# A change to a kernel

A Trainium2 kernel in raw Bass. Each change is traced through the code before it is run; then its result is given, and at the end why.

## The inputs

From the reference program:

~~~python
D_MODEL = 1024
BATCH = 1
SEQ = 256
DEPTH = 2
D_FF = 4 * D_MODEL
NORM_EPS = 1e-6
N_EVEN = (DEPTH + 1) // 2
N_ODD = DEPTH // 2
GDN_HEADS = 8
GDN_HEAD_DIM = 64
GDN_WIDTH = GDN_HEADS * GDN_HEAD_DIM
GDN_CONV = 4
GDN_CHUNK = 64
SC_WIDTH = D_MODEL - GDN_WIDTH
SC_CONV = 3
EVEN_IN = 4 * GDN_WIDTH + 2 * GDN_HEADS + 3 * SC_WIDTH
NSA_HEADS = 16
NSA_HEAD_DIM = D_MODEL // NSA_HEADS
NSA_KV_GROUPS = 4
NSA_HPG = NSA_HEADS // NSA_KV_GROUPS
NSA_KV_WIDTH = NSA_KV_GROUPS * NSA_HEAD_DIM
CMP_BLOCK = 32
CMP_STRIDE = 16
CMP_HIDDEN = 256
SEL_BLOCK = 64
N_SELECT = 16
WINDOW = 512
Q_BLOCK = 128
ODD_IN = NSA_HEADS * NSA_HEAD_DIM + 6 * NSA_KV_WIDTH + 3 * NSA_HEADS
ROPE_THETA = 500000.0
ROPE_DIM = NSA_HEAD_DIM // 4
N_A = DEPTH // 2
N_B = DEPTH - N_A
D_FF_2 = ((8 * D_MODEL // 3 + 127) // 128) * 128
FFN_RES_SCALE = 0.5
D_A = 2 * D_MODEL
CHUNK = 128
SGU_GROUPS = 8
SGU_GROUP_DIM = D_A // SGU_GROUPS
SB_HEADS = 16
SB_HEAD_DIM = D_MODEL // SB_HEADS
SB_KV_HEADS = 4
def setup_inputs(seed=0):
    out = dict(first_inputs(seed))
    for name, value in second_inputs(seed + 1).items():
        if name != "x":
            out[name + "_2"] = value
    return out
def setup_inputs(seed=0):
    import zlib
    import numpy as np
    out = dict(_drawn_inputs(seed))
    spreads = {}
    factors = {'mix_norm': 3.625,
     'mlp_norm': 12.65,
     'final_norm': 4.569,
     'ev_o_norm': 41.98,
     'od_cmp_pos': 17.961,
     'ffn_norm_2': 3.967,
     'mix_norm_2': 4.007,
     'a_ln_g_2': 35.484,
     'a_ln_b_2': 34.894,
     'a_b_s_2': 4.92,
     'kv_norm_2': 21.305,
     'final_norm_2': 8.404}
    for name, (base, spread) in spreads.items():
        noise = np.random.default_rng([zlib.crc32(name.encode()), seed]).standard_normal(out[name].shape)
        drawn = base * np.exp(spread * noise) if base else spread * noise
        out[name] = jnp.asarray(drawn.astype(out[name].dtype))
    for name, factor in factors.items():
        out[name] = (out[name] * factor).astype(out[name].dtype)
    return out
~~~

## The kernel

This version passes the check below. Parts that the changes do not touch are left out, as marked.

~~~python
from contextlib import ExitStack
import concourse.bass as bass
from concourse import mybir
F32 = mybir.dt.float32
F32R = mybir.dt.float32r
ACT = mybir.ActivationFunctionType
ALU = mybir.AluOpType
AXX = mybir.AxisListType.X
P = 128
T = 256
TT = T // P
D = 1024
DK = D // P
NB = 512
PK = 4
PANEL = PK * NB
# ... lines 17 to 19 left out
EPS = 1e-6
# ... lines 21 to 43 left out
        self.panel, self.block = panel, block
def lay_out_products(layers):
    owner = {"ev": "mix0", "od": "mix1"}
    out, panel, block = {}, 0, 0
# ... lines 48 to 78 left out
    for level in range(1, 7):
        half = 1 << (level - 1)
# ... lines 81 to 103 left out
def build(nc, dram, layers=LAYERS):
    prod, panels = lay_out_products(layers)
# ... lines 106 to 138 left out
    with ExitStack() as ctx:
# ... lines 140 to 156 left out
        w_hi = sb("w_hi", [P, 2, PANEL], F32R)
        w_lo = sb("w_lo", [P, 2, PANEL], F32R)
        x_sb = sb("x_sb", [P, TT, D])
        h_both = sb("h_both", [P, 2, DK, T], F32R)
        h_hi, h_lo = h_both[:, 0, :, :], h_both[:, 1, :, :]
# ... lines 162 to 206 left out
        gd_kz = view("gd_kz", [P, TT, NB], 74 * KB)
# ... lines 208 to 210 left out
        gd_sq = view("gd_sq", [P, TT, NB], 88 * KB)
# ... lines 212 to 215 left out
        gd_o = view("gd_o", [P, TT, NB], 8 * KB)
# ... lines 217 to 227 left out
        gd_qss = view("gd_qss", [P, 2, TT, 8], par_at + 1920)
        gd_gc = view("gd_gc", [P, T], 88 * KB)
        gd_ro = view("gd_ro", [P, TT, 3, 8], par_at + 2048)
# ... lines 231 to 271 left out
        ps = ctx.enter_context(nc.psum_tensor("ps", [P, 8, NB], F32))
        acc = [[ps[:, 2 * b + t, :] for t in range(TT)] for b in range(2)]
# ... lines 274 to 280 left out
        hi_ready = sem("hi_ready")
        lo_ready = sem("lo_ready")
        w_used = sem("w_used")
# ... lines 284 to 334 left out
        gd_ybl = sem("gd_ybl")
# ... lines 336 to 346 left out
        gd_kvs = sem("gd_kvs")
# ... lines 348 to 365 left out
        gd_wts = sem("gd_wts")
# ... lines 367 to 374 left out
        gd_of = sem("gd_of")
        gd_oq = sem("gd_oq")
        gd_or = sem("gd_or")
        gd_on = sem("gd_on")
        gd_zn = sem("gd_zn")
# ... lines 380 to 441 left out
        if "mix0" in layers:
            read["ev_in"], read["ev_out"] = (gd_in, 0, TT), (x_ready, at["mix0"][1], TT)
# ... lines 444 to 451 left out
        block = ctx.enter_context(nc.Block())
        mixers = [a for a in layers if a in ("mix0", "mix1", "sb")]
# ... lines 454 to 460 left out
        def y_banks(layer, tt=0):
            before = sum(TT * (1 if a == "mix0" else 2) for a in mixers[:mixers.index(layer)])
            return before + tt * (1 if layer == "mix0" else 2)
# ... lines 464 to 469 left out
                return 4 + par
            return 7 if par and u in (0, 1, 5, 7, 8, 9) else 6
        def parts_until(u):
            return sum(ns_parts[:u + 1])
# ... lines 474 to 480 stand in the diff
        def _(sp):
            def load(slot, panel, wait_lo):
                if wait_lo is not None:
                    sp.wait_ge(lo_ready, wait_lo)
# ... lines 485 to 493 left out
            for q in range(2, min(RING, panels)):
# ... lines 495 to 497 left out
            turns = (panels - RING) // RING
# ... lines 499 to 502 left out
            for q in range(RING + RING * max(turns, 0), panels):
                load(q % RING, q, 2 * (q - RING) + 2)
            for half in range(2):
                cols = slice(half * NB, (half + 1) * NB)
# ... lines 507 to 512 left out
        def _(pe):
            def multiply(q, b, bs, i, j, a_hi, a_lo, k_at=0, halves=(0, 1)):
                panel = q.panel + q.per * b + j
                slot = (q.panel + q.per * bs + j) % 2
                nk = min(PK, q.kt - PK * j)
# ... lines 518 to 520 left out
                for s in halves:
# ... lines 522 to 528 left out
                    pe.wait_ge(hi_ready, 2 * panel + s + 1)
                    for kk in range(s * half, (s + 1) * half):
                        k = PK * j + kk
                        hi = w_hi[:, slot, kk * NB:(kk + 1) * NB]
# ... lines 533 to 536 left out
                    pe.wait_ge(lo_ready, 2 * panel + s + 1)
                    for kk in range(s * half, (s + 1) * half):
                        k = PK * j + kk
                        lo = w_lo[:, slot, kk * NB:(kk + 1) * NB]
# ... lines 541 to 544 left out
                if 1 in halves:
                    done.then_inc(w_used, 1)
            def multiply_turned(q, b, bs, halves=(0, 1)):
# ... lines 548 to 550 left out
                for s in halves:
# ... lines 552 to 558 left out
                    pe.wait_ge(hi_ready, 2 * panel + s + 1)
# ... lines 560 to 563 left out
                for s in halves:
                    pe.wait_ge(lo_ready, 2 * panel + s + 1)
# ... lines 566 to 569 left out
                if 1 in halves:
                    done.then_inc(w_used, 1)
            def multiply_by_tile(q, b, first_j, a_hi, a_lo):
                bank = acc[(q.block + b) % 2]
                for tt in range(TT):
                    rows = slice(tt * P, (tt + 1) * P)
                    for j in range(first_j, q.per):
# ... lines 577 to 579 left out
                        for s in range(2):
                            if tt == 0:
                                pe.wait_ge(hi_ready, 2 * panel + s + 1)
                            for kk in range(s * half, (s + 1) * half):
                                hi = w_hi[:, panel % 2, kk * NB:(kk + 1) * NB]
                                pe.matmul(bank[tt], a_hi[:, PK * j + kk, rows], hi, start=False, stop=False)
                                pe.matmul(bank[tt], a_lo[:, PK * j + kk, rows], hi, start=False, stop=False)
                            if tt == 0:
                                pe.wait_ge(lo_ready, 2 * panel + s + 1)
                            for kk in range(s * half, (s + 1) * half):
                                lo = w_lo[:, panel % 2, kk * NB:(kk + 1) * NB]
                                done = pe.matmul(bank[tt], a_hi[:, PK * j + kk, rows], lo, start=False,
                                                 stop=(PK * j + kk == q.kt - 1))
                        if tt == 1:
                            done.then_inc(w_used, 1)
# ... lines 595 to 647 left out
            def hidden_layer(layer, f_count):
# ... lines 649 to 665 left out
                for b in range(down.blocks):
                    for j in range(down.per):
                        if b == 0:
                            pe.wait_ge(t_lo, t0 + min(PK * (j + 1), down.kt) // f_count)
# ... lines 670 to 688 left out
            def out_product(layer, q):
                for b in range(q.blocks):
                    for j in range(q.per):
                        if b == 1 and j == 1 and early_norm(layer):
                            norm_batch(early_norm(layer), 0)
                        if b == 0:
                            pe.wait_ge(y_lo, y_banks(layer, TT) - (1 if j == 0 and layer != "mix0" else 0))
                        multiply(q, b, b, 0, j, h_hi, h_lo)
            def transpose_y(layer, tt, src, tiles=8, bank=4):
                n = y_before(layer) + tt
                pe.wait_ge(y_tm, n + 1)
                for f in range(tiles):
                    done = pe.transpose(ps[:, bank + f // 4, f % 4 * P:(f % 4 + 1) * P],
                                        src[:, f * P:(f + 1) * P], ident)
                done.then_inc(y_tps, 1)
            def spatial_gating():
                q, out = prod["sgu_in"], prod["sgu_out"]
                t0 = at["sgu"][0] + 2
                def mix(pair):
                    if pair == 2:
                        pe.wait_ge(sgu_in, TT * q.blocks)
                    elif pair:
                        pe.wait_ge(sgu_s, TT * pair)
# ... lines 712 to 741 left out
            def out_part(layer, out, i, s, parts=(0, 1)):
# ... lines 743 to 745 left out
                pe.wait_ge(hi_ready, 2 * panel + s + 1)
                for kk in parts:
                    k = 2 * i + kk
                    hi = w_hi[:, panel % 2, (2 * s + kk) * NB:(2 * s + kk + 1) * NB]
# ... lines 750 to 754 left out
                pe.wait_ge(lo_ready, 2 * panel + s + 1)
                for kk in parts:
                    k = 2 * i + kk
                    lo = w_lo[:, panel % 2, (2 * s + kk) * NB:(2 * s + kk + 1) * NB]
# ... lines 759 to 762 left out
                if 1 in parts:
                    if s == 1:
                        done.then_inc(w_used, 1)
# ... lines 766 to 869 left out
            def delta_rule():
                q, out = prod["ev_in"], prod["ev_out"]
                tiles = ((0, 0), (1, 1), (0, 1), (1, 0))
                def half(c):
                    return slice(64 * c, 64 * c + 64)
                def block_t(n):
                    pe.wait_ge(gd_in, TT * (n + 1))
                    if n == 0:
                        pe.wait_ge(t_lo, at["mix0"][0] + 2)
# ... lines 879 to 952 left out
                def value_solutions(tt):
# ... lines 954 to 957 left out
                    for u in range(8):
                        par, pair = u // 4, u % 4
                        h, at_col = 2 * pair + par, (4 * tt + pair) * 64
                        for c in range(2):
                            done = pe.matmul(ps[half(c), 6 + par, at_col:at_col + 64], gd_xt[half(c), tt, u, :],
                                             gd_v[half(c), tt, h * 64:(h + 1) * 64], start=(tt == 0 and pair == 0), stop=True,
                                             skip_group_check=True)
                    done.then_inc(gd_up, 1)
                def key_solutions(tt):
                    pe.wait_ge(gd_iv, TT * 5)
                    for pair in range(4):
                        at_col = (4 * tt + pair) * 64
                        for c, par in tiles:
                            h = 2 * pair + par
                            done = pe.matmul(ps[half(par), 4 + c, at_col:at_col + 64], gd_kg[half(c), tt, h * 64:(h + 1) * 64],
                                             gd_xt[half(c), tt, 4 * par + pair, :], start=(tt == 0 and pair == 0), stop=True,
                                             skip_group_check=True)
                    done.then_inc(gd_wp, 1)
                def from_state(n):
                    tt, c = n // 2, n % 2
                    if n:
                        pe.wait_ge(gd_st, n)
                        pe.wait_ge(gd_wts, tt + 1)
                        for pair in range(4):
                            for par in range(2):
                                at_col = (4 * tt + pair) * 64
                                done = pe.matmul(ps[half(c), 6 + par, at_col:at_col + 64], gd_wt[half(par), tt, c, pair, :],
                                                 gd_s[half(par), pair, :], start=False, stop=True, skip_group_check=True)
# ... lines 986 to 990 left out
                    for pair in range(4):
                        for par in range(2):
                            at_col = (4 * tt + pair) * 64
                            toks = slice(tt * P + 64 * c, tt * P + 64 * c + 64)
                            done = pe.matmul(ps[half(c), 2 + par, at_col:at_col + 64], gd_c[half(par), 4 + pair, toks],
                                             gd_s[half(par), pair, :], start=(tt == 0 and pair == 0), stop=True, skip_group_check=True)
                    done.then_inc(gd_qs, 1)
                def from_values(n):
                    tt, c = n // 2, n % 2
# ... lines 1000 to 1008 stand in the diff
                    for u in range(8):
                        h = 2 * (u % 4) + u // 4
# ... lines 1011 to 1016 stand in the diff
                    for s in halves:
                        pe.wait_ge(hi_ready, 2 * panel + s + 1)
                        for kk in (2 * s, 2 * s + 1):
                            k = PK * j + kk
                            hi = w_hi[:, panel % 2, kk * NB:(kk + 1) * NB]
                            for tt in range(TT):
                                rows = slice(tt * P, (tt + 1) * P)
                                bank = acc[(out.block + b) % 2][tt]
                                pe.matmul(bank, h_hi[:, k, rows], hi, start=(k == 0), stop=False)
                                pe.matmul(bank, h_lo[:, k, rows], hi, start=False, stop=False)
                        pe.wait_ge(lo_ready, 2 * panel + s + 1)
                        for kk in (2 * s, 2 * s + 1):
                            k = PK * j + kk
                            lo = w_lo[:, panel % 2, kk * NB:(kk + 1) * NB]
                            for tt in range(TT):
                                rows = slice(tt * P, (tt + 1) * P)
                                bank = acc[(out.block + b) % 2][tt]
                                done = pe.matmul(bank, h_hi[:, k, rows], lo, start=False, stop=(k == DK - 1))
                    if 1 in halves:
                        done.then_inc(w_used, 1)
                enter("mix0", q)
# ... lines 1038 to 1078 left out
                for level in range(2, 7):
                    for tt in range(TT):
                        level_p(level, tt)
                    for tt in range(TT):
                        level_x(level, tt)
                value_solutions(0)
                value_solutions(1)
                key_solutions(0)
# ... lines 1087 to 1104 stand in the diff
                if early_norm("mix0"):
                    norm_batch(early_norm("mix0"), 0)
                out_panel(3, (1,))
            def sparse_attention():
                q, out = prod["od_in"], prod["od_out"]
                spare = acc[(q.block + 3) % 2], acc[(q.block + 4) % 2]
# ... lines 1111 to 1349 left out
        def _(act):
            act.preload_act_table_set("silu_and_others")
            def split(q, b, bs, i, j, halves=(0, 1)):
                static = q.panel + q.per * bs + j
                panel = q.panel + q.per * b + j
                half = min(PK, q.kt - PK * j) // 2 * NB
                if static == 0 and halves == (0,):
                    act.wait_ge(raw_first, 16)
                elif 0 in halves or static == 0:
                    act.wait_ge(raw_full[static % RING], 16 * (static // RING + 1) + 16 * i)
                    if static >= 2:
                        act.wait_ge(w_used, panel - 1)
                for s in halves:
                    part = slice(s * half, (s + 1) * half)
                    act.activation(w_hi[:, static % 2, part], raw[:, static % RING, part],
                                   ACT.Copy).then_inc(hi_ready, 1)
# ... lines 1366 to 1442 left out
            def hidden_layer(layer, f_count):
# ... lines 1444 to 1450 left out
                def low_part(b, bs):
                    bank = 2 * ((up.block + bs) % 2)
                    act.wait_ge(w_used, up.panel + b + 1)
# ... lines 1454 to 1532 left out
            def copy_block(q, dst, done_sem, func=ACT.Copy):
                def evacuate(b):
                    act.wait_ge(w_used, q.panel + q.per * (b + 1))
# ... lines 1536 to 1545 left out
            def next_norm(layer, panels_used):
                if early_norm(layer):
                    act.wait_ge(w_used, panels_used)
# ... lines 1549 to 1556 left out
            def spatial_gating():
# ... lines 1558 to 1560 left out
                def evacuate(b):
                    act.wait_ge(w_used, q.panel + q.per * (b + 1))
# ... lines 1563 to 1593 left out
            def split_part(out, i, s):
                panel = out.panel + i
                act.wait_ge(raw_full[panel % RING], 16 * (panel // RING + 1))
                act.wait_ge(w_used, panel - 1)
                part = slice(2 * s * NB, 2 * (s + 1) * NB)
                act.activation(w_hi[:, panel % 2, part], raw[:, panel % RING, part], ACT.Copy).then_inc(hi_ready, 1)
# ... lines 1600 to 1603 left out
            def stick_breaking():
# ... lines 1605 to 1634 left out
                def weights(u):
# ... lines 1636 to 1676 left out
            def delta_rule():
                q, out = prod["ev_in"], prod["ev_out"]
                def evacuate(b):
                    act.wait_ge(w_used, q.panel + q.per * (b + 1))
                    if 0 < b < 6:
                        act.wait_ge(gd_tp, b)
                    for tt in range(TT):
                        dst, func = (tm[:, tt, :], ACT.Copy) if b < 6 else (gd_z[:, tt, :], ACT.Silu)
                        act.activation(dst, acc[(q.block + b) % 2][tt], func, scale=rstd[:, tt:tt + 1]).then_inc(gd_in, 1)
# ... lines 1686 to 1709 left out
                def squares(src, tt):
                    act.activation(gd_sq[:, tt, :], src, ACT.Square).then_inc(gd_tks, 1)
# ... lines 1712 to 1759 left out
                split(q, 6, 6, 0, 1)
                store(5)
                for n in range(10):
                    act.wait_ge(gd_pp, n + 1)
# ... lines 1764 to 1778 stand in the diff
                split(out, 1, 1, 0, 0)
                store_y("mix0", 0, tiles=4, bank=6, k_at=4)
                store_y("mix0", 1, tiles=4, bank=7, k_at=4)
                split(out, 1, 1, 0, 1)
                next_norm("mix0", out.panel + 3)
            def sparse_attention():
                q, out = prod["od_in"], prod["od_out"]
                spare = 2 * ((q.block + 3) % 2), 2 * ((q.block + 4) % 2)
                def evacuate(b):
                    act.wait_ge(w_used, q.panel + q.per * (b + 1))
                    for tt in range(TT):
                        src = acc[(q.block + b) % 2][tt]
# ... lines 1791 to 1943 left out
        def _(dve):
            def split(q, b, bs, i, j, halves=(0, 1)):
                static = q.panel + q.per * bs + j
                panel = q.panel + q.per * b + j
                half = min(PK, q.kt - PK * j) // 2 * NB
                for s in halves:
                    part = slice(s * half, (s + 1) * half)
                    dve.wait_ge(hi_ready, 2 * panel + s + 1)
                    dve.tensor_tensor(w_lo[:, static % 2, part], raw[:, static % RING, part],
                                      w_hi[:, static % 2, part].bitcast(F32), ALU.subtract).then_inc(lo_ready, 1)
# ... lines 1954 to 1968 left out
            def residual():
# ... lines 1970 to 1977 left out
                elif q.name == "ev_out" and b == 0:
                    dve.wait_ge(w_used, q.panel + 3)
                else:
                    dve.wait_ge(w_used, q.panel + q.per * (b + 1))
# ... lines 1982 to 1984 left out
                for tt in range(TT):
                    cols = x_sb[:, tt, b * NB:(b + 1) * NB]
                    factor = scale if isinstance(scale, float) else scale[:, tt:tt + 1]
                    dve.scalar_tensor_tensor(cols, bank[tt], factor, cols, ALU.mult, ALU.add).then_inc(x_ready, 1)
# ... lines 1989 to 2009 left out
            def hidden_layer(layer, f_count):
# ... lines 2011 to 2016 left out
                def summed(b, bs):
# ... lines 2018 to 2024 left out
                    dve.tensor_tensor(by_tile(tm[:, 1, :]), two[bank][:, :, 0:T], by_tile(tm[:, 0, :]), ALU.add).then_inc(hid_sum, 1)
# ... lines 2026 to 2109 left out
            def final_norm():
# ... lines 2111 to 2115 left out
                for tt in range(TT):
                    if tt == 0:
                        dve.wait_ge(out_first, 3)
                    else:
                        dve.wait_ge(w_used, q.panel + q.per * (b + 1))
                    dve.scalar_tensor_tensor(x_sb[:, tt, cols], bank[tt], scale[:, tt:tt + 1], x_sb[:, tt, cols],
                                             ALU.mult, ALU.add).then_inc(x_ready, 1)
# ... lines 2123 to 2125 left out
                    dve.scalar_tensor_tensor(ms[:, tt:tt + 1], ss_half[:, 1, tt:tt + 1], 1.0 / D, ms[:, tt:tt + 1],
                                             ALU.mult, ALU.add).then_inc(ms_ready, 1)
# ... lines 2128 to 2161 left out
            def spatial_gating():
# ... lines 2163 to 2165 left out
                for b in range(1, q.blocks):
# ... lines 2167 to 2169 left out
                    if b == 4:
                        dve.wait_ge(sgu_in, TT * 4)
                        dve.tensor_reduce(v_stat[:, 1, :], v_sums[:, :, :], AXX, ALU.add).then_inc(sgu_mean, 1)
# ... lines 2173 to 2175 left out
                    if b == 6:
                        dve.wait_ge(sgu_rs, 3)
                        dve.wait_ge(sgu_params, 64)
                        for tt in range(TT):
# ... lines 2180 to 2185 left out
                            dve.tensor_tensor(v, v, ln_rows[:, 1, :], ALU.add).then_inc(sgu_v, 1)
                            if tt == 0:
                                split(q, 7, 7, 0, 0)
                def gate(pair):
                    dve.wait_ge(sgu_in, TT * (5 + pair))
                    for tt in range(TT):
                        dve.wait_ge(sgu_mix, TT * pair + tt + 1)
# ... lines 2193 to 2215 left out
            def split_part(out, i, s):
                panel = out.panel + i
                part = slice(2 * s * NB, 2 * (s + 1) * NB)
                dve.wait_ge(hi_ready, 2 * panel + s + 1)
                dve.tensor_tensor(w_lo[:, panel % 2, part], raw[:, panel % RING, part],
                                  w_hi[:, panel % 2, part].bitcast(F32), ALU.subtract).then_inc(lo_ready, 1)
# ... lines 2222 to 2235 left out
            def stick_breaking():
                q, out = prod["sb_q"], prod["sb_out"]
                def minus_absolute(u):
# ... lines 2239 to 2248 left out
                    dve.scalar_tensor_tensor(soft, soft, -2.0, z, ALU.mult, ALU.add).then_inc(sb_mag, 1)
                def softplus(u):
                    soft = sb_soft[:, u % 6, :]
                    dve.wait_ge(sb_ln, u + 1)
                    dve.scalar_tensor_tensor(soft, ps[:, 4 + u % 3, :], 0.0, soft, ALU.max, ALU.add).then_inc(sb_sp, 1)
# ... lines 2254 to 2274 left out
            def step(ins):
                taken[0] += 1
                ins.then_inc(dve_step, 1)
                dve.wait_ge(dve_step, taken[0])
            def each_head(ap):
                return ap.rearrange("p (h d) -> p h d", d=64)
# ... lines 2281 to 2284 left out
            def delta_rule():
# ... lines 2286 to 2300 left out
                def gates():
                    dve.wait_ge(gates_ps, 2)
                    dve.wait_ge(rstd_ready, at["mix0"][2] + 1)
# ... lines 2304 to 2322 left out
                def decays():
                    dve.wait_ge(gd_gx, 1)
                    for par in range(2):
                        rows = slice(64 * par, 64 * par + 64)
                        done = dve.tensor_copy(gd_dec[rows, :, :, :].rearrange("p c t h -> p (c t) h"),
                                               gd_exp[rows, 2:4, :, :].rearrange("p c t (h r) -> p r (c t) h", r=2)[:, par])
                    step(done)
                def key_factor():
                    for tt in range(TT):
                        dve.wait_ge(gd_tks, 2 * tt + 1)
                        done = dve.tensor_reduce(gd_kss[:, 0, tt, :], each_head(gd_sq[:, tt, :]), AXX, ALU.add)
                    done.then_inc(gd_ssr, 1)
                    dve.wait_ge(gd_ssr, 1)
                    step(dve.tensor_scalar(gd_kss[:, 1, :, :], gd_kss[:, 0, :, :], 1.0, EPS, ALU.mult, ALU.add))
                    step(dve.reciprocal(gd_kss[:, 0, :, :], gd_kss[:, 1, :, :]))
# ... lines 2338 to 2340 left out
                def level1(tt):
                    mask = cst("level1").unsqueeze(1).broadcast_to([P, 8, 64])
                    eye = cst("eye64").unsqueeze(1).broadcast_to([P, 8, 64])
                    step(dve.tensor_tensor(gd_xt[:, tt], gd_zt[:, tt], mask, ALU.mult))
                    step(dve.tensor_tensor(gd_xt[:, tt], eye, gd_xt[:, tt], ALU.subtract))
# ... lines 2346 to 2353 left out
                def from_old_state(n):
                    tt, c = n // 2, n % 2
                    rows = slice(64 * c, 64 * c + 64)
                    o = gd_o[rows, tt, :].rearrange("p (q r d) -> p r q d", r=2, d=64)
                    dve.wait_ge(gd_qs, n + 1)
                    dve.tensor_tensor(o, ps[rows, 2:4, tt * 256:(tt + 1) * 256].rearrange("p r (q d) -> p r q d", d=64),
                                      by_unit(gd_exp[rows, 0, tt, :]), ALU.mult).then_inc(gd_os, 1)
                def output(tt):
                    dve.wait_ge(gd_os, 2 * tt + 2)
                    dve.wait_ge(gd_av, 2 * tt + 2)
# ... lines 2364 to 2375 stand in the diff
                split(q, 1, 1, 0, 1)
                dve.wait_ge(gates_split, 1)
                dve.tensor_tensor(gd_wab_both[:, :, 1, :], gd_wab[:, :].rearrange("p (k n) -> p k n", n=16),
                                  gd_wab_both[:, :, 0, :].bitcast(F32), ALU.subtract).then_inc(gates_split, 1)
# ... lines 2380 to 2405 left out
                for tt in range(TT):
                    dve.wait_ge(gd_tks, tt + 5)
                    done = dve.tensor_reduce(gd_qss[:, 0, tt, :], each_head(gd_sq[:, tt, :]), AXX, ALU.add)
# ... lines 2409 to 2419 left out
                for tap in range(3):
                    for f in range(4):
# ... lines 2422 to 2424 left out
                        else:
                            done = dve.scalar_tensor_tensor(dst, src, w, dst, ALU.mult, ALU.add)
                    step(done)
                x = [gd_xx[:, tt].rearrange("p u i -> p (u i)") for tt in range(TT)]
                xt = [gd_xt[:, tt].rearrange("p u i -> p (u i)") for tt in range(TT)]
                for level in range(2, 7):
                    for tt in range(TT):
                        if level < 6:
                            dve.wait_ge(gd_dx, TT * (level - 2) + tt + 1)
# ... lines 2434 to 2436 left out
                            dve.tensor_tensor(xt[tt], xt[tt], ps[:, 3 + 2 * tt, :], ALU.subtract).then_inc(gd_iv, 1)
                    for tt in range(TT if level < 6 else 0):
                        dve.wait_ge(gd_xi, TT * (level - 2) + tt + 1)
                        dve.transpose(xt[tt], x[tt]).then_inc(gd_iv, 1)
# ... lines 2441 to 2446 stand in the diff
                for n in range(4):
                    tt, c = n // 2, n % 2
                    rows = slice(64 * c, 64 * c + 64)
                    if n:
# ... lines 2451 to 2456 left out
                        dve.wait_ge(gd_up, TT)
                    src = ps[rows, 6:8, tt * 256:(tt + 1) * 256].rearrange("p r (q d) -> p r q d", d=64)
                    dve.tensor_tensor(units(gd_vt[rows, tt]), src, by_unit(gd_kss[rows, 2, tt, :]), ALU.mult).then_inc(gd_vs, 1)
                    if n:
# ... lines 2461 to 2467 stand in the diff
                        else:
                            dve.tensor_copy(gd_s[:, :, :], new).then_inc(gd_st, 1)
# ... lines 2470 to 2483 stand in the diff
                store_y("mix0", 0, tiles=4, bank=6, k_at=4)
                store_y("mix0", 1, tiles=4, bank=7, k_at=4)
                split(out, 1, 1, 0, 1)
                pending.append((out, 0, 1.0))
                residual()
                if early_norm("mix0"):
                    norm_store(early_norm("mix0"), 0)
                pending.append((out, 1, 1.0))
            def sparse_attention():
                q, out = prod["od_in"], prod["od_out"]
                def compression_input(kv):
# ... lines 2495 to 2499 left out
                    for half in range(2):
                        for par in range(2):
                            rows = slice(64 * par, 64 * par + 64)
# ... lines 2503 to 2506 left out
                            dve.tensor_tensor(dst, taps, pos, ALU.add).then_inc(ns_x, 1)
                def store_compressed():
                    step(dve.memset(ns_kct[:, :, :, :].rearrange("p g r n -> p (g r n)"), 0.0))
                    dve.wait_ge(ns_kvp, 1)
                    for par in range(2):
                        rows = slice(64 * par, 64 * par + 64)
# ... lines 2513 to 2519 left out
                def rotate_queries(half):
# ... lines 2521 to 2531 left out
                    dve.tensor_tensor(x2, rot[:, 2], rot[:, 3], ALU.add).then_inc(ns_rope, 1)
                def spread(ap):
                    return ap.unsqueeze(2).broadcast_to([P, 16, 16])
                def compressed_maxima(half):
                    c = ns_c[:, half, :, :].rearrange("p t (s n) -> p (t s) n", n=16)
                    dve.wait_ge(ns_cs, half + 1)
                    for tt in range(TT):
                        add = cst("cmp_add")[:, 16 * tt:16 * tt + 16]
# ... lines 2540 to 2677 left out
        def _(pool):
            pool.wait_ge(params_loaded, 16)
            pool.wait_ge(x2_loaded, 16)
            def inverse_rms(layer):
                r0 = at[layer][2]
                pool.wait_ge(ss_ready, sums_before(layer) + (2 * TT if layer == "fin1" else 3 * TT if after_final(layer) else TT))
                if layer == "fin2":
                    pool.tensor_scalar(ms[:, :], ss_half[:, 0, :], 1.0 / D, EPS, ALU.mult, ALU.add).then_inc(ms_ready, 1)
# ... lines 2686 to 2695 left out
                if layer == "fin1":
                    pool.tensor_scalar(ms[:, :], ss_half[:, 0, :], 1.0 / D, EPS, ALU.mult, ALU.add).then_inc(ms_ready, 1)
# ... lines 2698 to 2704 left out
                pool.tensor_scalar(ms[:, :], sums[:, :], 1.0 / D, EPS, ALU.mult, ALU.add).then_inc(ms_ready, 1)
# ... lines 2706 to 2722 left out
            def spatial_gating():
# ... lines 2724 to 2732 left out
                pool.tensor_tensor(v_stat[:, 2, :], v_sq[:, :, 0], v_sq[:, :, 1], ALU.add).then_inc(sgu_rs, 1)
                pool.wait_ge(sgu_rs, 1)
                pool.tensor_scalar(v_stat[:, 1, :], v_stat[:, 2, :], 1.0 / (2 * D), LN_EPS, ALU.mult,
                                   ALU.add).then_inc(sgu_rs, 1)
# ... lines 2737 to 2739 left out
            def step(ins):
                taken[0] += 1
                ins.then_inc(pool_step, 1)
                pool.wait_ge(pool_step, taken[0])
            def delta_rule():
# ... lines 2745 to 2771 left out
                step(pool.tensor_tensor(gd_kss[:, 3, :, :], gd_kss[:, 1, :, :], half, ALU.pow))
                pool.tensor_tensor(gd_kss[:, 3, :, :], gd_kss[:, 3, :, :], gd_kss[:, 1, :, :], ALU.mult).then_inc(gd_nk, 1)
                def masks(level):
                    for tt in range(TT):
                        if level >= 4:
                            pool.wait_ge(gd_pp, TT * (level - 4) + tt + 1)
                        pool.tensor_tensor(gd_ml[:, level % 2, tt], gd_zt[:, tt],
                                           cst(f"level{level}").unsqueeze(1).broadcast_to([P, 8, 64]), ALU.mult).then_inc(gd_mlr, 1)
# ... lines 2780 to 2791 left out
                                       ALU.mult).then_inc(gd_kvs, 1)
                for level in range(4, 7):
                    masks(level)
                for tt in range(TT):
# ... lines 2796 to 2810 stand in the diff
                    pool.wait_ge(x_ready, at["mix1"][1])
                for dst, name in ((ns_pos[:, :, :], "ns_pos"), (ns_wg[:, :], "ns_wg"), (ns_w2k[:, :, :], "ns_w2k"),
                                  (ns_w2v[:, :, :], "ns_w2v")):
                    pool.dma_start(dst, dram[name]).then_inc(ns_params, 16)
                pool.dma_start(ns_w1[:, :, :, :], dram["ns_w1"]).then_inc(ns_w1_in, 16)
# ... lines 2816 to 2825 left out
                pool.tensor_tensor(x2, ns_krot[:, 2], ns_krot[:, 3], ALU.add).then_inc(ns_kr, 1)
# ... lines 2827 to 2838 left out
            for layer in layers:
                if layer == "mix0":
# ... lines 2841 to 2854 left out
def lay_out(a, layers=LAYERS):
    import numpy as np
    def panels(w):
        w = np.asarray(w)
        k, n = w.shape
        kt, blocks = k // P, n // NB
        per = -(-kt // PK)
        out = np.zeros((blocks, per * PK, P, NB), np.float32)
        out[:, :kt] = w.reshape(kt, P, blocks, NB).transpose(2, 0, 1, 3)
        return out.reshape(blocks, per, PK, P, NB).transpose(0, 1, 3, 2, 4).reshape(blocks * per, P, PANEL)
# ... lines 2865 to 2877 left out
    ev_out = np.asarray(a["ev_w_out"])[0]
# ... lines 2879 to 2882 left out
    weights = {
        "ev_in": ev_main, "ev_out": np.concatenate([ev_out[512:], ev_out[:512]]),
# ... lines 2885 to 2888 left out
        "kv": a["w_kv_2"], "sb_q": a["b_w_q_2"][0], "sb_out": a["b_w_o_2"][0],
    }
    for i in range(2):
        for j in range(2):
# ... lines 2893 to 2899 stand in the diff
        "ffn00": a["ffn_norm_2"][0][0], "ffn01": a["ffn_norm_2"][0][1], "ffn10": a["ffn_norm_2"][1][0],
        "ffn11": a["ffn_norm_2"][1][1], "sgu": a["mix_norm_2"][0], "sb": a["mix_norm_2"][1], "kv": a["kv_norm_2"],
        "fin1": a["final_norm"],
    }
# ... lines 2904 to 2906 left out
    const[:, CONST_AT["norm0"][0]:CONST_AT["norm0"][1]] = norm_t[:, NORMS.index("mix0")]
# ... lines 2908 to 2935 left out
~~~

## The check

Each version is built for the chip and then run in the instruction-level simulator with its race detector on. The run must end, and the outputs must be finite and agree with the reference within bounds. A version can fail by a data race, a semaphore race, a deadlock, NaN or inf, wrong values, a read of memory that it has not written, or a refusal by the build. The simulator fills memory that was never written with NaN and refuses most reads of bytes that still belong to an earlier tile.

## Change 1, to the kernel above

~~~diff
--- before.py
+++ after.py
@@ -474,7 +474,7 @@
         def steps(first, blocks):
             turns = (blocks - first) // RING
             return turns, first + RING * turns
-        EV_ORDER = ((0, 0), (1, 0), (0, 1), (1, 1))
+        EV_ORDER = ((1, 0), (0, 0), (0, 1), (1, 1))
         def out_block(i, s):
             return s if i == 3 else 1 - s
         @block.sync
@@ -1000,9 +1000,11 @@
                     pe.wait_ge(gd_vs, n + 1)
                     if n < 3:
                         pe.wait_ge(gd_kvs, tt + 5)
+                        if n == 1:
+                            pe.wait_ge(gd_wts, TT)
                         for u in range(8):
                             pair, par = u // 2, u % 2
-                            done = pe.matmul(ps[half(par), 1, pair * 64:(pair + 1) * 64], gd_kz[half(c), tt, u * 64:(u + 1) * 64],
+                            done = pe.matmul(ps[half(par), 4 if n else 1, pair * 64:(pair + 1) * 64], gd_kz[half(c), tt, u * 64:(u + 1) * 64],
                                              gd_vt[half(c), tt, 4 * par + pair, :], start=(pair == 0), stop=True,
                                              skip_group_check=True)
                         done.then_inc(gd_dp, 1)
@@ -1011,6 +1013,19 @@
                         done = pe.matmul(ps[half(c), 5 if tt else 0, h * 64:(h + 1) * 64], gd_at[half(c), tt, u, :], gd_vt[half(c), tt, u, :],
                                          start=(u == 0), stop=True, skip_group_check=True)
                     done.then_inc(gd_av, 1)
+                def panel_rows(n, tt, kk):
+                    b, j = EV_ORDER[n]
+                    panel = out.panel + n
+                    k = PK * j + kk
+                    bank = acc[(out.block + b) % 2][tt]
+                    rows = slice(tt * P, (tt + 1) * P)
+                    hi = w_hi[:, panel % 2, kk * NB:(kk + 1) * NB]
+                    lo = w_lo[:, panel % 2, kk * NB:(kk + 1) * NB]
+                    pe.wait_ge(hi_ready, 2 * panel + kk // 2 + 1)
+                    pe.matmul(bank, h_hi[:, k, rows], hi, start=(k == 0), stop=False)
+                    pe.matmul(bank, h_lo[:, k, rows], hi, start=False, stop=False)
+                    pe.wait_ge(lo_ready, 2 * panel + kk // 2 + 1)
+                    return pe.matmul(bank, h_hi[:, k, rows], lo, start=False, stop=False)
                 def out_panel(n, halves=(0, 1)):
                     b, j = EV_ORDER[n]
                     panel = out.panel + n
@@ -1087,18 +1102,27 @@
                 key_solutions(1)
                 pe.wait_ge(gd_in, TT * 7)
                 from_state(0)
+                pe.wait_ge(gd_ybl, 1)
                 for n in range(4):
+                    if n:
+                        panel_rows(0, 1, n - 1)
                     from_values(n)
                     if n < 3:
                         from_state(n + 1)
-                pe.wait_ge(gd_ybl, 1)
+                panel_rows(0, 1, 3)
                 pe.wait_ge(gd_os, 4)
-                out_panel(0)
+                out_panel(1, (0,))
+                pe.wait_ge(gd_of, 1)
+                for kk in range(PK):
+                    done = panel_rows(0, 0, kk)
+                done.then_inc(w_used, 1)
                 transpose_y("mix0", 0, gd_o[:, 0, :], tiles=4, bank=6)
-                pe.wait_ge(gd_of, TT)
-                out_panel(1, (0,))
-                transpose_y("mix0", 1, gd_o[:, 1, :], tiles=4, bank=7)
-                out_panel(1, (1,))
+                for kk in (2, 3):
+                    for tt in range(TT):
+                        done = panel_rows(1, tt, kk)
+                    if kk == 2:
+                        transpose_y("mix0", 1, gd_o[:, 1, :], tiles=4, bank=7)
+                done.then_inc(w_used, 1)
                 pe.wait_ge(y_lo, y_banks("mix0", TT))
                 out_panel(2)
                 out_panel(3, (0,))
@@ -1764,15 +1788,18 @@
                     act.activation(gd_p[:, n % 2].rearrange("p u i -> p (u i)"), ps[:, 6 + n % 2, :], ACT.Copy).then_inc(gd_ps, 1)
                     if n == 1:
                         evacuate(6)
+                        split(out, 0, 0, 0, 0, (0,))
+                    if n == 3:
+                        split(out, 0, 0, 0, 0, (1,))
                     if n == 5:
                         act.wait_ge(gd_yb, 1)
                         act.activation(h_hi[:, 0:4, :], gd_sc[:, :, :], ACT.Copy).then_inc(gd_ybh, 1)
+                split(out, 0, 0, 0, 1, (0,))
                 act.wait_ge(gd_wp, TT)
                 for tt in range(TT):
                     act.activation(gd_wt[:, tt].rearrange("p c q i -> p c (q i)"), ps[:, 4:6, tt * 256:(tt + 1) * 256], ACT.Copy,
                                    scale=-1.0).then_inc(gd_wts, 1)
-                split(out, 0, 0, 0, 0)
-                split(out, 0, 0, 0, 1)
+                split(out, 0, 0, 0, 1, (1,))
                 for tt in range(TT):
                     act.wait_ge(gd_of, tt + 1)
                     act.activation(gd_sq[:, tt, :], gd_o[:, tt, :], ACT.Square).then_inc(gd_oq, 1)
@@ -2364,12 +2391,15 @@
                     dve.tensor_tensor(gd_o[:, tt, :], gd_o[:, tt, :], ps[:, 5 if tt else 0, :], ALU.add).then_inc(gd_of, 1)
                 def output_squares(tt):
                     dve.wait_ge(gd_oq, tt + 1)
-                    dve.tensor_reduce(gd_ro[:, tt, 0, :], each_head(gd_sq[:, tt, :]), AXX, ALU.add).then_inc(gd_or, 1)
+                    step(dve.tensor_reduce(gd_ro[:, tt, 0, :], each_head(gd_sq[:, tt, :]), AXX, ALU.add))
+                    dve.wait_ge(gd_zn, 1)
+                    dve.scalar_tensor_tensor(gd_ro[:, tt, 2, :], gd_ro[:, tt, 0, :], 1.0 / 64, gd_qss[:, 1, tt, :],
+                                             ALU.mult, ALU.add).then_inc(gd_or, 1)
                 def output_norm(tt):
                     dve.wait_ge(gd_on, tt + 1)
                     step(dve.tensor_tensor(each_head(gd_o[:, tt, :]), each_head(gd_o[:, tt, :]), of_heads(gd_ro[:, tt, 0, :]), ALU.mult))
                 def gate_output(tt):
-                    dve.wait_ge(gd_zn, 2)
+                    dve.wait_ge(gd_zn, 3)
                     dve.tensor_tensor(gd_o[:, tt, :], gd_o[:, tt, :], gd_z[:, tt, :], ALU.mult).then_inc(y_tm, 1)
                 enter("mix0", q)
                 split(q, 1, 1, 0, 0)
@@ -2441,6 +2471,10 @@
                     if level == 2:
                         dve.wait_ge(gd_ts, 6)
                         dve.tensor_tensor(gd_sc[:, :, :], gd_sc[:, :, :], gd_b[:, :, :], ALU.mult).then_inc(gd_yb, 1)
+                    if level in (3, 4):
+                        split(out, 0, 0, 0, 0, halves=(level - 3,))
+                    if level == 6:
+                        split(out, 0, 0, 0, 1, halves=(0,))
                     if level == 5:
                         dve.wait_ge(gd_ybh, 1)
                         dve.tensor_tensor(h_lo[:, 0:4, :], gd_sc[:, :, :], h_hi[:, 0:4, :].bitcast(F32), ALU.subtract).then_inc(gd_ybl, 1)
@@ -2461,7 +2495,7 @@
                         from_old_state(n - 1)
                     if n < 3:
                         dve.wait_ge(gd_dp, n + 1)
-                        new = ps[:, 1, 0:256].rearrange("p (q d) -> p q d", d=64)
+                        new = ps[:, 4 if n else 1, 0:256].rearrange("p (q d) -> p q d", d=64)
                         if n:
                             dve.wait_ge(gd_sdr, n)
                             dve.tensor_tensor(gd_s[:, :, :], gd_sd[:, :, :], new, ALU.add).then_inc(gd_st, 1)
@@ -2470,14 +2504,12 @@
                     if n == 2:
                         output(0)
                 from_old_state(3)
+                output(1)
                 output_squares(0)
-                split(out, 0, 0, 0, 0, halves=(0,))
-                output(1)
-                split(out, 0, 0, 0, 0, halves=(1,))
+                split(out, 0, 0, 0, 1, halves=(1,))
                 output_squares(1)
                 output_norm(0)
                 gate_output(0)
-                split(out, 0, 0, 0, 1)
                 output_norm(1)
                 gate_output(1)
                 split(out, 1, 1, 0, 0)
@@ -2796,15 +2828,14 @@
                     pool.tensor_tensor(heads(gd_kz[:, tt, :]), heads(gd_k[:, tt, :]), of_heads(gd_exp[:, 1, tt, :]),
                                        ALU.mult).then_inc(gd_kvs, 1)
                 pool.wait_ge(gd_ssr, 2)
-                step(pool.tensor_scalar(gd_qss[:, 1, :, :], gd_qss[:, 0, :, :], 64 * EPS, 64 * EPS * EPS, ALU.mult, ALU.add))
+                pool.tensor_scalar(gd_qss[:, 1, :, :], gd_qss[:, 0, :, :], 64 * EPS, 64 * EPS * EPS, ALU.mult,
+                                   ALU.add).then_inc(gd_zn, 1)
                 pool.wait_ge(gd_in, TT * 7)
                 for tt in range(TT):
                     z = heads(gd_z[:, tt, :])
                     pool.tensor_tensor(z, z, gd_onorm[:, :].unsqueeze(1).broadcast_to([P, 8, 64]), ALU.mult).then_inc(gd_zn, 1)
                 for tt in range(TT):
                     pool.wait_ge(gd_or, 1 + tt)
-                    step(pool.tensor_scalar(gd_ro[:, tt, 1, :], gd_ro[:, tt, 0, :], 1.0 / 64, 0.0, ALU.mult, ALU.add))
-                    step(pool.tensor_tensor(gd_ro[:, tt, 2, :], gd_ro[:, tt, 1, :], gd_qss[:, 1, tt, :], ALU.add))
                     pool.tensor_tensor(gd_ro[:, tt, 0, :], gd_ro[:, tt, 2, :], cst("neg_half")[:, 0:8], ALU.pow).then_inc(gd_on, 1)
             def sparse_attention():
                 if at["mix1"][1]:
@@ -2893,7 +2924,7 @@
             weights[f"ffn{i}{j}_up"] = a["ffn_w_in_2"][i][j]
             weights[f"ffn{i}{j}_down"] = a["ffn_w_out_2"][i][j]
     stream = np.concatenate([panels_by_rows(weights[n]) if n in ("od_out", "sb_out") else
-                             panels(weights[n])[[0, 2, 1, 3]] if n == "ev_out" else
+                             panels(weights[n])[[2, 0, 1, 3]] if n == "ev_out" else
                              turned_panels(weights[n], n.startswith("ffn")) if n.endswith("_up") else panels(weights[n]) for n in prod])
     norms = {
         "mix0": a["mix_norm"][0], "mlp0": a["mlp_norm"][0], "mix1": a["mix_norm"][1], "mlp1": a["mlp_norm"][1],
~~~

### Trace

1. The hunks in order.
- `EV_ORDER` and the stream order `[2, 0, 1, 3]`: panel n carries (b, j) = (1,0), (0,0), (0,1), (1,1).
- PE `from_values`: a wait `gd_wts >= TT` at n == 1; the state update goes to bank 4 for n = 1, 2, and bank 1 for n = 0.
- PE `panel_rows`: new, three matmuls into `acc[(out.block + b) % 2][tt]`.
- PE tail: panel 0, tt 1 moves inside the chunk loop; the waits on `gd_ybl` and `gd_of` move; two hand-placed `w_used` increments.
- ACT: the splits of panels 0 and 1 move earlier, by halves.
- DVE: `output_squares` takes over the mean-plus-epsilon from Pool; `gd_zn` waits 1 and 3; splits move; `new` reads bank 4.
- Pool: the `gd_qss[:, 1]` write increments `gd_zn`; two steps go.

2. Weight order. `panels` lays out index `b * per + j` with kt = 8, per = 2. Indices 2, 0, 1, 3 are (1,0), (0,0), (0,1), (1,1), equal to `EV_ORDER`. Block 0 finishes at panel 2, so `w_used >= q.panel + 3` still fits; block 1 finishes at panel 3.

3. Which banks? `acc[b][t]` is bank 2b + t. The value of `out.block` is left out. The old tail ran `out_panel(0)` (b = 0) after `gd_os >= 4`, which frees banks 2 and 3, and panel 1 (b = 1) after `gd_of >= TT`, which frees bank 0. That fits b = 0 on banks 2, 3 and b = 1 on banks 0, 1. So `panel_rows(0, 1, kk)` writes bank 1, `panel_rows(0, 0, kk)` bank 0, and panel 1 banks 2 and 3.

4. Bank 1. `from_values(0)` writes it, and DVE reads `new` from it after `gd_dp >= 1`, incrementing `gd_st` to 1. Does `panel_rows(0, 1, 0)` overwrite it early? It follows `from_state(1)`, which holds `pe.wait_ge(gd_st, n)` with n = 1. The read is complete. `start=(k == 0)` clears the bits of bank 1 on all four quadrants. Later starts go to banks 4, 0, 5, 2, 3, 6 and 7, and the Trainium skill, "PSUM — Partial Sum Buffer", limits the clear to the bank that holds the output.

5. Bank 4. `key_solutions` fills banks 4 and 5; ACT reads `ps[:, 4:6, ...]` twice, raising `gd_wts` to 1 and 2. `from_values(1)` waits for 2 before its write. At n = 2 the write follows `from_state(2)` with `gd_st >= 2`, the DVE read of n = 1. Each `start=(pair == 0)` covers only the two quadrants of `half(par)`, and the other pairs overwrite on cleared bits. Bank 5 is written at n = 2, later than the same wait.

6. Banks 0, 2, 3, 6, 7. Bank 0 is read by `output(0)`, which raises `gd_of` to 1; PE waits for that before `panel_rows(0, 0, 0)`. `out_panel(1, (0,))` starts banks 2 and 3 after `gd_os >= 4`. `stop=(k == DK - 1)` falls in panels 2 and 3. The removed `gd_of >= TT` also guarded nothing for bank 7: the transposes wait on `y_tm`, raised after the last reads of banks 6 and 7. Bank 5 is next touched beyond `y_lo`, after `output(1)`.

7. `w_used` and the weight slots. Let P0 = `out.panel`. The first increment (P0 + 1) rides the last matmul of panel 0; the second (P0 + 2) rides `panel_rows(1, 1, 3)`, the last of panel 1. The Trainium skill, "TensorE: Matmul & The Clock Gate", states that matmuls finish in program order, so each covers the earlier reads. ACT's `split(out, 0, 0, 0, 0, (0,))` has `static == panel == P0` and waits `w_used >= P0 - 1`; panel P0 + 1 waits for P0. `evacuate(6)` already waited `q.panel + q.per * 7`, the last input panel by the printed `split(q, 6, 6, 0, 1)`, which is P0. The `(1,)` calls have no wait, but write the other half of a slot already released.

8. `hi_ready` and `lo_ready` counts. ACT issues P0 half 0 (n = 1), P0 half 1 (n = 3), P0+1 half 0 (after the loop), P0+1 half 1 (after `gd_wts`). DVE issues the same four at level 3, 4, 6 and after `output_squares(0)`. The order matches `2 * panel + s + 1`.

9. A cycle? Levels 2 to 6 give ten `gd_pp` counts, n = 2(level − 2) + tt. DVE after level 3 needs ACT past n = 1; after level 4, past n = 3; after level 6, past n = 9, which level 6 itself consumed. ACT then waits `gd_wp`, which needs `gd_iv >= 10`, raised before that DVE split. The raw panel load waits on `lo_ready` of panels RING earlier; RING is left out. In the tail, PE's `gd_of >= 1`, `y_tm` and `lo_ready` for P0+1 half 1 come from DVE, whose waits include `gd_qs`, `gd_av`, `gd_os`, `gd_oq`, `gd_zn`, `hi_ready` and `gd_on`. ACT reaches its squares after a split with no wait. `gd_ybl` rises at level 5. No cycle shows.

10. `gd_zn` values. Pool raises it three times: the `gd_qss[:, 1]` write, then z for tt 0 and tt 1. `gate_output` waits for 3, all of them. `output_squares` waits for 1. Which increment meets it? The old first instruction was a `step`, whose `pool.wait_ge(pool_step, ...)` held the z products back; that wait is removed. Only `pool.wait_ge(gd_in, TT * 7)` stands between, and it depends on ACT. The Trainium skill, "GPSIMD Engine Reference", says consecutive Pool instructions are no barrier between cores, but that each core takes its share of N before N+1 and that completion needs all eight cores. An instruction N+1 then cannot complete before every core has passed N. The page does not state outright that the increments land in order, so a reported ambiguity at value 1 remains possible, not shown.

11. `gd_ro` and `gd_qss`. The reduce writes `gd_ro[:, tt, 0]`; `step` orders it before the `scalar_tensor_tensor` read. That instruction writes `[:, tt, 2]` and raises `gd_or` to tt + 1; Pool waits `1 + tt`, reads slot 2 and overwrites slot 0, whose DVE read has completed. `output_norm` waits `gd_on`. The value is ss/64 + `gd_qss[:, 1]`, as before. Both SBUF inputs start at partition 0, fp32, shape [128, 8]. Slot 1 is no longer written or read. `gd_ro` at `par_at + 2048` begins where the 128 bytes of `gd_qss` end.

12. `h_hi`, `h_lo`. Panels 0 and 1 read k = 0..3, written before `gd_ybl`, now awaited ahead of the first `panel_rows`. `store_y` writes k = 4..7, read only after `y_lo`. `output(1)` ahead of `output_squares(0)` has its own `gd_os >= 4` wait on the preceding `from_old_state(3)`.

13. Weighing. No fault is certain. The possible one is the wait `gd_zn >= 1` on three unseparated Pool increments. The riskiest new access is `panel_rows(0, 1, 0)` restarting bank 1, closed by `pe.wait_ge(gd_st, n)` in `from_state(1)`; it rests on the bank parity inferred in step 3. The forecast is a pass.

Verdict before the run: it passes the check (chance of passing: 77 in 100).

### Result

The version passed the check. It also gave the right result on a Trainium2 chip.

## Why change 1 passed

A near version failed with a data race:

~~~text
PsumBankConflict: PSUM bank conflict (core 0): PE WRITE(ps) and the earlier Activation READ(ps) both use PSUM bank 4, partitions 0-31, and nothing orders them: the earlier instruction is Activation instruction #105 and engine PE is only synchronized with Activation instructions through #104.
Prior Instruction I-8152 : ACT Activation out=[dt.float32@gd_wt_86_set+512:[[1024, 128], [1, 512]]] in=[dt.float32@ps_set+2304:[[4096, 128], [512, 2], [1, 256]], 0, -1, 0] func=ActivationFunctionType.Copy  update:S[gd_wts]++1
[cut]
~~~

From that version to this one:

~~~diff
--- before.py
+++ after.py
@@ -1001,4 +1001,6 @@
                     if n < 3:
                         pe.wait_ge(gd_kvs, tt + 5)
+                        if n == 1:
+                            pe.wait_ge(gd_wts, TT)
                         for u in range(8):
                             pair, par = u // 2, u % 2
~~~

The easiest place to break is PSUM bank 4. The change moves the state update there for n = 1 and 2 (`4 if n else 1`), so that bank 1 is free for `panel_rows(0, 1, n - 1)`. Bank 4 also holds the `key_solutions` results, which ACT copies out of `ps[:, 4:6, tt * 256:(tt + 1) * 256]` once per tt, raising `gd_wts` to 1 and then 2.

`from_state(1)` waits only for `gd_wts >= tt + 1`, which is 1. The added `pe.wait_ge(gd_wts, TT)` at n == 1 holds the first bank 4 write until both copies finish.

The near version lacks that wait. Its message names ACT instruction #105, I-8152: a read at `ps_set+2304`, which is 4 × 512 + 256, so bank 4 and the tt = 1 copy. PE is synchronized only through #104, likely the tt = 0 copy. The PE write is likely the first matmul of `from_values(1)`, columns 0 to 63, while the read covers columns 256 to 511.

The deciding rule stands on the PSUM page cited in step 4: two engines on one bank and quadrant collide even at different addresses. The message agrees. Before the change the update went to bank 1, and the bank 5 write at n = 2 follows `from_state(2)`, which waits for `gd_wts >= 2`.

The trace in hindsight. Step 5 decided it: `from_values(1)` waits for `gd_wts` 2 before writing bank 4. Step 13 named bank 1 as the riskiest access; the near version's run points to bank 4, and step 5 did not note that `from_state(1)` waits only for 1. Step 3 inferred the bank parity with `out.block` left out; step 9 rested on a left-out RING and unprinted `gd_pp` increments, with the `gd_iv` count only partly printed; step 7 inferred P0 from `split(q, 6, 6, 0, 1)`. The pass is consistent with all three. The checker raised no ambiguity on `gd_zn >= 1` from step 10; the chip run gave the right result, which does not prove the increments always land in order.

To carry over. When a change moves a matmul output to another PSUM bank, list every ScalarE and VectorE read or write of that bank and quadrant, in any columns, and check that PE is ordered after the last such access of each engine, not only the one its data depends on.
